# A change to a kernel

A Trainium2 kernel in Tile. Each change is traced through the code before it is run; then its result is given, and at the end why.

## The inputs

From the reference program:

~~~python
D_MODEL = 1024
BATCH = 1
SEQ = 512
DEPTH = 1
CHUNK = 64
HEAD_DIM = 64
D_A = 384
HEADS_A = D_A // HEAD_DIM
D_B = 256
HEADS_B = D_B // HEAD_DIM
D_C = 384
HEADS_C = D_C // HEAD_DIM
D_MIX = D_A + D_B + D_C
IN_COLS = 2 * D_A + 3 * D_B + 2 * D_C
CONV_A_WIDTH = 31
CONV_B_WIDTH = 3
SG_BLOCK = 128
PEER_HEADS = 8
D_KEY = 256
N_KEYS = 128
N_EXPERTS = N_KEYS * N_KEYS
TOPK = 16
PEER_BLOCK = 128
PLE_DIM = 256
EPS = 1e-6
DEPTH_2 = 2
N_MIXERS = 2
N_GLA = (DEPTH_2 + 1) // 2
N_MLA = DEPTH_2 // 2
GLA_HEADS = 4
GLA_DK = D_MODEL // 2 // GLA_HEADS
GLA_DV = D_MODEL // GLA_HEADS
GLA_GATE_RANK = 16
GLA_TAU = 16.0
GLA_CHUNK = 64
MLA_HEADS = 8
MLA_NOPE = 128
MLA_ROPE = 64
MLA_VDIM = 128
MLA_Q_RANK = 384
MLA_KV_RANK = 256
ROPE_THETA = 10000.0
Q_BLOCK = 128
D_FF = -(-8 * D_MODEL // (3 * 256)) * 256
_drawn_inputs = setup_inputs
def setup_inputs(seed=0):
    out = dict(first_inputs(seed))
    for name, value in second_inputs(seed + 1).items():
        if name != "x":
            out[name + "_2"] = value
    return out
def setup_inputs(seed=0):
    import zlib
    import numpy as np
    out = dict(_drawn_inputs(seed))
    spreads = {}
    factors = {'conv_a_b': 2.802,
     'ln_a_b': 6.004,
     'ln_c_g': 4.249,
     'ln_c_b': 8.0,
     'g_ffn': 4.868,
     'g_ple': 5.77,
     'norm_mix_2': 2.954,
     'norm_ffn_2': 3.144,
     'gla_g_out_2': 5.14,
     'mla_g_q_2': 8.0,
     'mla_g_kv_2': 8.0,
     'final_norm_2': 2.829}
    for name, (base, spread) in spreads.items():
        noise = np.random.default_rng([zlib.crc32(name.encode()), seed]).standard_normal(out[name].shape)
        drawn = base * np.exp(spread * noise) if base else spread * noise
        out[name] = __import__('jax').numpy.asarray(drawn.astype(out[name].dtype))
    for name, factor in factors.items():
        out[name] = (out[name] * factor).astype(out[name].dtype)
    return out
~~~

## The kernel

This version passes the check below. Parts that the changes do not touch are left out, as marked.

~~~python
from contextlib import ExitStack, contextmanager
import numpy as np
import concourse.bass as bass
import concourse.tile as tile
from concourse import mybir
from concourse.masks import make_identity
F32 = mybir.dt.float32
F32R = mybir.dt.float32r
BF16 = mybir.dt.bfloat16
I32 = mybir.dt.int32
U32 = mybir.dt.uint32
AF = mybir.ActivationFunctionType
ALU = mybir.AluOpType
AX = mybir.AxisListType
PSUM = bass.MemoryType.PSUM
DRAM = bass.MemoryType.DRAM
P = 128
S = 512
NT = S // P
# ... lines 20 to 25 stand in the diff
TOPK = 16
ROWS = [16 // (i + 1) for i in range(16)]
NCAND = sum(ROWS)
E2 = 128
GE = 4
# ... lines 31 to 35 left out
GH = 4
GCH = 64
LEVELS = (32, 16, 8, 4, 2, 1)
FULL = slice(0, S)
HALVES = (slice(0, S // 2), slice(S // 2, S))
HS = S // 2
EARLY = 4
MH = 8
# ... lines 44 to 50 stand in the diff
]
COFF = {}
_o = 0
for _n, _w in COLS:
    COFF[_n] = (_o, _w)
# ... lines 56 to 70 stand in the diff
        o = (u % self.ub) * P
# ... lines 72 to 78 stand in the diff
        self.gen = self.make(self.hs, sl)
        next(self.gen)
    def step(self):
        next(self.gen, None)
    def ready(self):
        if not self.hs:
            self.start(HALVES[0])
            self.step()
            self.step()
            self.start(HALVES[1])
        return self
def run(gen):
    for _ in gen:
        pass
def weave(gens, fill=(), every=1):
    gens, fill, n = list(gens), list(fill), 0
    while gens or fill:
        gens = [g for g in gens if next(g, g) is not g]
        n += 1
        if fill and (n % every == 0 or not gens):
            fill.pop(0)()
class Net:
    def __init__(self, ctx, tc, A):
        self.ctx, self.tc, self.nc, self.A = ctx, tc, tc.nc, A
# ... lines 103 to 109 left out
        self.np = pool("np", 1)
        self.mp = pool("mp", 4)
        self.pp = pool("pp", 1, space=PSUM)
        self.dp = pool("dp", 1, space=DRAM)
        self.ident = self.cp.tile([P, P], F32, tag="ident", name="ident")
# ... lines 115 to 124 left out
    def col(self, name, i, n=1):
        o = COFF[name][0] + i
        return self.cols[:, o : o + n]
    def g(self, dt=F32, name="g"):
        return self.gp.tile([P, S], dt, tag="g", name=self.nm(name))
    @contextmanager
    def phase(self, name):
        with self.tc.tile_pool(name=name, bufs=1) as pool:
            before, self.xp = self.xp, pool
            yield pool
            self.xp = before
    def e(self, tag, bufs, dt=F32):
        return self.xp.tile([P, S], dt, tag=tag, name=self.nm(tag), bufs=bufs)
    def small(self, w, dt=F32, tag="sm", bufs=4):
        return self.mp.tile([P, w], dt, tag=f"{tag}{w}", name=self.nm(tag), bufs=bufs)
    def ps(self, tag="mm", bufs=4):
# ... lines 141 to 151 stand in the diff
            c = slice(o, min(o + chunk, w))
            nc.scalar.copy(h[:, c], raw[:, c])
            nc.gpsimd.tensor_tensor(lo[:, c], raw[:, c], h[:, c].bitcast(F32), ALU.subtract)
        return h, lo
    def split(self, src, tag=None, bufs=1, tags=None):
        nc = self.nc
        if tags is not None:
            h, lo = (self.e(t, b, F32R) for t, b in tags)
        else:
            new = (lambda n: self.g(F32R, n)) if tag is None else (lambda n: self.e(tag + n, bufs, F32R))
            h, lo = new("h"), new("l")
        nc.scalar.copy(h, src)
        nc.vector.tensor_tensor(lo, src, h.bitcast(F32), ALU.subtract)
        return h, lo
    def mm3(self, out, w, x, start, stop):
        nc = self.nc
        nc.tensor.matmul(out, w[0], x[0], start=start, stop=False)
        nc.tensor.matmul(out, w[0], x[1], start=False, stop=False)
        nc.tensor.matmul(out, w[1], x[0], start=False, stop=stop)
    def proj(self, st, u0, xs, sl=FULL):
        out = self.ps()[:, : sl.stop - sl.start]
        for k, (h, lo) in enumerate(xs):
            self.mm3(out, st.unit(u0 + k), (h[:, sl], lo[:, sl]), k == 0, k == len(xs) - 1)
        return out
    def proj_out(self, st, xs, late, add, then=None, steps=iter(()), done=None):
        nk = KD // 2
        for n in range(KD):
            add(n, self.proj(st, n * nk, xs), FULL)
            next(steps, None)
        run(steps)
        self.proj_halves(st, KD * nk, late, add, then, done)
    def proj_halves(self, st, u0, xs, add, then=None, done=None):
        for sl in HALVES:
            for n in range(KD):
                add(n, self.proj(st, u0 + n * len(xs), xs, sl), sl)
                if then is not None and sl.start and n in (1, 4):
                    then.step()
            if done is not None:
# ... lines 190 to 213 stand in the diff
                    nc.vector.tensor_tensor(acc, acc, q, ALU.add)
            out.append((acc, q))
        return out
    def sums(self, sq, ss=None):
        n = len(sq) * HS // P
        ss = self.psm()[:, :n] if ss is None else ss
        for t in range(n):
            acc, q = sq[t * P // HS]
            c = slice(t * P % HS, t * P % HS + P)
            self.nc.tensor.matmul(ss[:, t : t + 1], acc[:, c], self.ones, start=True, stop=False)
            self.nc.tensor.matmul(ss[:, t : t + 1], q[:, c], self.ones, start=False, stop=True)
# ... lines 225 to 242 stand in the diff
        rb = self.psm()[:, :w]
        for t in range(w // P):
            self.nc.tensor.transpose(
# ... lines 246 to 260 stand in the diff
        yield
        r = self.rsqrt(self.sums(sq), dim, (sl.stop - sl.start) // P)
        yield
        then(self.spread(r, sl))
    def normed(self, X, g, rb, hs, sl=FULL, sh=None):
        nc = self.nc
        for k, (h, lo) in enumerate(hs):
            for o in range(sl.start, sl.stop, HS):
# ... lines 269 to 277 left out
                else:
                    nc.scalar.activation(h[:, c], t, AF.Identity, bias=sh(k))
                    nc.vector.scalar_tensor_tensor(lo[:, c], t, sh(k), h[:, c].bitcast(F32), ALU.add, ALU.subtract)
    def scaled_split(self, x, g, tags=None):
        nc = self.nc
        h, lo = (self.g(F32R, n) for n in "hl") if tags is None else (self.e(t, b, F32R) for t, b in tags)
        nc.scalar.activation(h, x, AF.Copy, scale=g)
# ... lines 285 to 296 stand in the diff
        blk = self.col("blk", 0, 2)
        w = 2 * NT
        def stats(tiles):
            ss = self.psm()
            for c, y in enumerate(tiles):
                for t in range(NT):
                    o = c * w + 2 * t
# ... lines 304 to 325 stand in the diff
            out(o)
    def mixers(self, X, then=None):
        def add(n, p, sl):
            self.nc.vector.tensor_tensor(X[n][:, sl], X[n][:, sl], p, ALU.add)
        with self.phase("mx") as mx:
            ys, late, steps = self.mix(X, mx)
            self.proj_out(Stream(self, "w_out"), ys, late, add, then, steps)
# ... lines 333 to 345 stand in the diff
        nc.scalar.copy(rs, self.spread(rc))
        wsT = mx.tile([P, 6, P], F32, tag="wsT", name="wsT")
        nc.sync.dma_start(wsT, self.A["w_sT"])
# ... lines 349 to 364 stand in the diff
        yp = []
# ... lines 366 to 384 stand in the diff
        vp = [self.ps()[:, :384] for _ in range(NT)]
        for k0 in range(0, KD, KD // 2):
            for t in range(NT):
# ... lines 388 to 396 stand in the diff
            nc.vector.tensor_tensor(h6(v), h6(v), m[:, :, None].to_broadcast([P, 6, 64]), ALU.add)
            q = self.g(name="sq")
# ... lines 399 to 416 stand in the diff
            for k in range(1, 3):
# ... lines 418 to 454 stand in the diff
        g = lambda k: self.col("g_ffn", k)
        return Prep(self, lambda hs, sl: self.norm(X, D, lambda rb: self.normed(X, g, rb, hs, sl), sl))
    def peer(self, X, pre=None):
        nc, tc = self.nc, self.tc
        act_d = self.dp.tile([SPILL // GE, P, GE, S], F32, tag="act_d", name="act_d")
        g_d = self.dp.tile([S // GB, P, E2, GB], F32, tag="g_d", name="g_d")
        v3 = lambda a: a.rearrange("p (b t) -> p b t", t=GB)
        with self.phase("pk") as pk:
            a4_ = lambda: pk.tile([P, GE, S], F32, tag="a4", name=self.nm("a4"), bufs=2)
            pre = (pre or self.peer_norm(X)).ready()
# ... lines 465 to 495 left out
            with tc.tile_pool(name="pr", bufs=1) as pr:
# ... lines 497 to 515 left out
    def route(self, pre, pr, fill):
# ... lines 517 to 525 left out
        st = Stream(self, "w_q")
        qs, todo = {}, list(range(EARLY, 2 * HP))
        def evict(n, p, sl):
# ... lines 529 to 550 left out
        def pairs(h, V, I):
# ... lines 552 to 575 left out
            for t in range(NT):
                eq = pr.tile([P, NCAND, TOPK], BF16, tag="eq", name=self.nm("eq"), bufs=2)
                nc.vector.tensor_tensor(eq, i50, cb[:, t, None, :].to_broadcast([P, NCAND, TOPK]), ALU.is_equal)
                ws.append(pr.tile([P, NCAND, TOPK], F32, tag="w", name=self.nm("w"), bufs=NT))
# ... lines 580 to 584 left out
        for h in range(HP):
            V = pr.tile([P, NT, 2, TOPK], F32, tag="V", name=self.nm("V"), bufs=2)
            I = pr.tile([P, NT, 2, TOPK], U32, tag="I", name=self.nm("I"), bufs=2)
# ... lines 588 to 595 left out
        mx = self.small(NT * HP, tag="gm")
# ... lines 597 to 601 left out
        rc = self.small(NT * HP, tag="gr")
# ... lines 603 to 614 left out
        for _ in range(4):
            next(fill, None)
        outs = []
        for src, dt in ((e1f, BF16), (e2f, BF16), (vals.rearrange("p t h k -> p (t h k)"), F32)):
# ... lines 619 to 671 left out
                p = self.ps("gg", 2)
# ... lines 673 to 682 left out
    def ple(self, X, then=None):
        nc = self.nc
        with self.phase("pl"):
# ... lines 686 to 690 left out
            g = lambda k: self.col("g_ple", k)
            half = KD // 2
            xs = [self.scaled_split(X[k], g(k)) for k in range(half)]
            late = [(self.e("x", KD, F32R), self.e("x", KD, F32R)) for k in range(half)]
            st, se = Stream(self, "w_pg"), Stream(self, "w_pe")
            pe, part = [], []
            rs = self.e("rs", 1)
            def scale(rb):
# ... lines 699 to 711 stand in the diff
            def add(n, p, sl):
                if sl == FULL:
                    nc.vector.tensor_tensor(part[n], p, rs, ALU.mult)
                    return
                t = self.e("pg", 4)[:, sl]
                nc.vector.tensor_tensor(t, part[n][:, sl], p, ALU.add)
                nc.scalar.activation(t, t, AF.Sigmoid)
                nc.gpsimd.tensor_tensor(t, t, pe[n][:, sl], ALU.mult)
                late_.append((n, t, sl))
                if len(late_) > 2:
                    last(*late_.pop(0))
# ... lines 723 to 729 stand in the diff
        c = ad.tile([P, D], F32, tag="c", name="c")
        nc.sync.dma_start(c, self.A["c"].to_broadcast([P, D]))
        nc.scalar.activation(c, c, AF.Silu)
        for i in range(96):
            w = ad.tile([P, D], F32, tag="w", name=self.nm("aw"), bufs=2)
            nc.sync.dma_start(w, self.A["ada_w"][i])
            nc.vector.tensor_tensor_reduce(w, w, c, 1.0, 0.0, ALU.mult, ALU.add, self.mod[:, i : i + 1])
        nc.vector.tensor_tensor(self.mod, self.mod, self.col("ada_b", 0, 96), ALU.add)
# ... lines 738 to 755 left out
    def modulate(self, X, i, j):
# ... lines 757 to 759 left out
        return Prep(self, lambda hs, sl: self.norm(X, D, lambda rb: self.normed(X, g, rb, hs, sl, sh), sl))
    def gate_add(self, X, i, j):
        o = 48 * i + 24 * j + 16
        def add(n, p, sl):
            x = X[n][:, sl]
            self.nc.vector.scalar_tensor_tensor(x, p, self.mod[:, o + n : o + n + 1], x, ALU.mult, ALU.add)
# ... lines 766 to 771 stand in the diff
            for k in range(KD):
                q = self.np.tile([P, HS], F32, tag="sq", name=self.nm("sq"), bufs=5)
                nc.scalar.activation(q, X[k][:, sl], AF.Square)
                if k == 0:
                    sq, sg = q, self.np.tile([P, HS], F32, tag="m", name=self.nm("sg"), bufs=3)
                    nc.vector.tensor_scalar(sg, q, self.gf2[:, k : k + 1], None, ALU.mult)
                else:
                    nc.vector.scalar_tensor_tensor(sg, q, self.gf2[:, k : k + 1], sg, ALU.mult, ALU.add)
                    if k < KD - 1:
                        nc.vector.tensor_tensor(sq, sq, q, ALU.add)
            yield
            ss = self.psm()[:, : 2 * n]
            self.sums([(sq, q)], ss[:, :n])
            for t in range(n):
                nc.tensor.matmul(
# ... lines 787 to 804 stand in the diff
            self.proj_out(Stream(self, "gla_w_out"), ys, late, self.gate_add(X, 0, 0), then, steps)
    def gla_mix(self, pre, gl):
        nc = self.nc
        hs = pre.hs
# ... lines 809 to 812 left out
        wl, wlh, wll = self.e("o", 4), self.e("o", 4, F32R), self.e("o", 4, F32R)
# ... lines 814 to 818 left out
        sq, sv, sr = Stream(self, "gla_w_qk"), Stream(self, "gla_w_v"), Stream(self, "gla_w_r")
        qk = [None] * 2 * GH
        b = []
        vt = [[None, None] for _ in range(NT)]
        rs, os_, ys = [None] * 2 * GH, [None] * GH, []
        def evict(n, p, sl=FULL):
# ... lines 825 to 827 left out
        def qk_(n):
            return lambda: evict(n, self.proj(sq, n * KD, hs))
        vp = []
        def v_(n, half):
            def f():
                if half == 0:
                    vp[:] = [self.ps() for _ in range(NT)]
                for t, p in enumerate(vp):
                    sl = slice(t * P, (t + 1) * P)
                    for kk in range(half * KD // 2, (half + 1) * KD // 2):
                        w = sv.unit(n * 32 + 4 * kk, 4)
                        self.mm3(p, (hs[kk][0][:, sl], hs[kk][1][:, sl]), w, kk == 0, kk == KD - 1)
                    if half:
                        vt[t][n] = self.e("v", 8)
                        nc.scalar.copy(vt[t][n], p)
            return f
        def r_(n):
            def f():
                p = self.proj(sr, n * KD, hs)
# ... lines 847 to 860 stand in the diff
            nc.tensor.matmul(z, wg[:16, h * P : (h + 1) * P], glr[:16], start=True, stop=True)
            bg = self.col("gla_b_gate", h)
            b.append(self.e(f"h{h}", 4))
            lm.append(self.e("v", 8))
            nc.scalar.activation(b[h], z, AF.Abs, bias=bg)
            nc.vector.tensor_scalar(lm[h], z, bg, 0.0, ALU.add, ALU.min)
        for a in b:
            nc.scalar.activation(a, a, AF.Exp, scale=-1.0)
        for a in b:
            nc.scalar.activation(a, a, AF.Ln, bias=1.0)
        for a, m in zip(b, lm):
# ... lines 872 to 877 stand in the diff
        def chain(h):
            return self.gla_chain(gl, h, at[h], qk[2 * h + 1], b[h], el[h], vt, os_)
        def gate(h):
            o = os_[h]
            def then(rb):
                for dv in range(2):
                    nc.vector.scalar_tensor_tensor(o[dv], o[dv], self.col("gla_g_out", dv), rb, ALU.mult, ALU.mult)
                    nc.vector.tensor_tensor(o[dv], o[dv], rs[2 * h + dv], ALU.mult)
                    ys.append(self.split(o[dv], tags=((f"h{h}", 4), (f"h{h}", 4))))
            return self.norm(o, 256, then)
        def after(h, nxt):
# ... lines 889 to 895 stand in the diff
        weave([gate(1), chain(2)], [r_(4), r_(5)], 2)
        weave([gate(2), chain(3)], [r_(6), r_(7)], 2)
        late = []
        def rest():
            yield from gate(3)
            late.extend(ys[4:])
        return ys[:4], late, rest()
# ... lines 903 to 946 left out
        nc.scalar.activation(d, d, AF.Exp, scale=1.0 / 16)
# ... lines 948 to 950 left out
        nc.scalar.activation(bh, bh, AF.Exp, scale=1.0 / 16)
# ... lines 952 to 961 left out
        op = [self.ps("gg", 2), self.ps("gg", 2)]
# ... lines 963 to 1032 left out
        nc.scalar.activation(t, ang, AF.Sin, scale=0.5)
# ... lines 1034 to 1045 left out
    def mla(self, X, pre=None, then=None):
        with self.phase("ml") as ml:
            ys = self.mla_mix((pre or self.modulate(X, 1, 0)).ready(), ml)
            self.proj_out(Stream(self, "mla_w_out"), ys[:4], ys[4:], self.gate_add(X, 1, 0), then)
    def mla_mix(self, pre, ml):
        nc = self.nc
        st, sv, su = Stream(self, "mla_w_in"), Stream(self, "mla_w_v"), Stream(self, "mla_w_up", 13)
        lat = {}
        def evict(n, p, sl=FULL):
# ... lines 1055 to 1060 left out
        steps = self.norm(
# ... lines 1062 to 1077 left out
        steps = self.norm(lq, 384, lambda rb: self.normed(lq, lambda k: self.col("mla_g_q", k), rb, cq))
# ... lines 1079 to 1091 left out
        qr, qn, kn, ops, ys = {}, {}, {}, {}, []
# ... lines 1093 to 1101 left out
        def probs(j):
# ... lines 1103 to 1111 left out
            mx, sm, rc = (self.small(1, tag=t) for t in ("mx", "smx", "rcx"))
# ... lines 1113 to 1120 left out
        def turned(j, pe):
            n = j % NT + 1
            tp = self.psm()
            for k in range(n):
                ks = slice(k * P, (k + 1) * P)
                nc.tensor.transpose(tp[:, ks], pe[:, ks], self.ident)
            ph, pl = self.g(F32R, "ph"), self.g(F32R, "pl")
            n *= P
            nc.scalar.copy(ph[:, :n], tp[:, :n])
            nc.vector.tensor_tensor(pl[:, :n], tp[:, :n], ph[:, :n].bitcast(F32), ALU.subtract)
            return ph, pl
        def weighed(j, ph, pl):
            h, i = divmod(j, NT)
            sl = slice(i * P, (i + 1) * P)
            hsl = slice((h % 4) * P, (h % 4 + 1) * P)
            if i == 0:
                ops[h] = self.ps("gg", 2)
            for k in range(i + 1):
                ks = slice(k * P, (k + 1) * P)
                v = vh[k][h // 4]
                self.mm3(ops[h][:, sl], (v[0][:, hsl], v[1][:, hsl]), (ph[:, ks], pl[:, ks]), k == 0, k == i)
            if i == NT - 1:
                ys.append(self.split(ops.pop(h), "y", KD))
        k_nope(0)
        q_rope(0)
# ... lines 1146 to 1152 stand in the diff
                if h < MH:
                    if j % NT == 0 and h % 2 == 0:
                        q_rope(h)
                    elif j % NT == 1:
# ... lines 1157 to 1168 stand in the diff
            self.ffn_(X, i, pre, then)
    def ffn_(self, X, i, pre, then):
        nc = self.nc
        pre = (pre or self.modulate(X, i, 1)).ready()
        si = Stream(self, f"ffn_w_in{i}")
        add = self.gate_add(X, i, 1)
        gs, sg = [None] * FT, {}
        def evict(n, p, sl=FULL):
# ... lines 1177 to 1198 left out
    def output(self, X, out, pre=None):
        pre = (pre or self.ending(X, out)).ready()
        pre.step()
        pre.step()
    def ending(self, X, out):
        nc = self.nc
        def f(hs, sl):
            sq = self.squares(X, sl)
            ts = []
            for k in range(KD):
                ts.append(self.g(name="xg")[:, sl])
                nc.gpsimd.tensor_scalar(ts[k], X[k][:, sl], self.col("final_norm", k), None, ALU.mult)
            yield
            r = self.rsqrt(self.sums(sq), D, HS // P)
            yield
            for q in range(KD // 4):
                for j in range(HS // P):
                    tp = self.ps()
                    for k in range(4):
                        x = ts[4 * q + k][:, j * P : (j + 1) * P]
                        nc.tensor.transpose(tp[:, k * P : (k + 1) * P], x, self.ident)
                    o = self.g(name="o")
                    if j:
                        nc.vector.tensor_scalar(o, tp, r[:, j : j + 1], None, ALU.mult)
                    else:
                        nc.scalar.activation(o, tp, AF.Copy, scale=r[:, j : j + 1])
                    i = sl.start // P + j
                    nc.sync.dma_start(out[i * P : (i + 1) * P, q * S : (q + 1) * S], o)
        return Prep(self, f)
def body(tc, A, out):
    with ExitStack() as ctx:
        net = Net(ctx, tc, A)
        X = net.load_x("xT")
# ... lines 1232 to 1245 left out
def _units(w):
    k, n = w.shape
    return np.ascontiguousarray(w.reshape(k // P, P, n // P, P).transpose(2, 0, 1, 3)).reshape(-1, P, P)
# ... lines 1249 to 1252 left out
def _units_early(w):
    u = _units(w)
    n = EARLY * w.shape[0] // P
    first = u[:n].reshape(EARLY, -1, P, P).swapaxes(0, 1).reshape(n, P, P)
    return np.concatenate([first, u[n:]], 0)
def _units_parts(w):
    h = w.shape[0] // 2
    return np.concatenate([_units(w[:h]), _units(w[h:])], 0)
def _blocks(u, ub=UB):
    n = u.shape[0] // ub
    return np.ascontiguousarray(u.reshape(n, ub, P, P).transpose(0, 2, 1, 3)).reshape(n, P, ub * P)
def _constants():
# ... lines 1265 to 1271 left out
    masks[:, MASKS - 1, :] = np.where(i <= j, 0.0, -1.0e30)
    blk = np.stack([p < 64, p >= 64], 1).astype(np.float32)
    return inv[(p % 64) // 2][:, None], np.where(p % 2 == 0, -1.0, 1.0).astype(np.float32)[:, None], blk, masks
def _layout(I):
    inv, sign, blk, masks = _constants()
# ... lines 1277 to 1282 stand in the diff
        "mla_g_kv": c(I["mla_g_kv_2"]), "final_norm": c(I["final_norm_2"]), "ada_b": c(I["ada_b_2"]),
        "conv_a_w": I["conv_a_w"][0].reshape(31, 3, P).transpose(2, 1, 0).reshape(P, 93),
        "conv_b_w": I["conv_b_w"][0].reshape(3, 2, P).transpose(2, 1, 0).reshape(P, 6),
        "inv_freq": inv, "sign": sign, "blk": blk,
    }
    A = {"cols": np.concatenate([cols[n].reshape(P, w) for n, w in COLS], 1), "masks": masks}
    A["xT"] = I["x"][0].T.reshape(KD, P, S)
    A["pT"] = I["p"][0, 0].T.reshape(2, P, S)
# ... lines 1291 to 1305 stand in the diff
    A["keysT"] = I["sub_keys"][0].reshape(2 * HP, P, P).transpose(2, 0, 1)
    u = I["expert_u"][0].reshape(P, E2 // 2, 2, KD, P)
    A["expert_u"] = np.ascontiguousarray(u.transpose(1, 4, 2, 3, 0)).reshape(E2 // 2, P, UB * P)
    nb = UB // GE
    v = I["expert_v"][0].reshape(P, E2 // GE, GE, KD // nb, nb, P)[:, ORDER]
    A["expert_v"] = np.ascontiguousarray(v.transpose(1, 3, 0, 4, 2, 5)).reshape(-1, P, UB * P)
    A["w_pg"] = _blocks(_units_parts(I["w_pg"][0]))
# ... lines 1313 to 1340 left out
        for c, n, ub in zip("abc", FFN, (FFN[0], 2 * FFN[1], UB)):
# ... lines 1342 to 1344 left out
def kernel(**inputs):
# ... lines 1346 to 1349 left out
    A = {
# ... lines 1351 to 1358 left out
~~~

## The check

Each version is built for the chip and then run in the instruction-level simulator with its race detector on. The run must end, and the outputs must be finite and agree with the reference within bounds. A version can fail by a data race, a semaphore race, a deadlock, NaN or inf, wrong values, a read of memory that it has not written, or a refusal by the build. The simulator fills memory that was never written with NaN and refuses most reads of bytes that still belong to an earlier tile. Tile gives a tile its slot at its first write; tiles of one tag take their slots in the order in which the code first writes them, while other ready work may be reordered; a deadlock over slots is found when the kernel is built.

## Change 1, to the kernel above

~~~diff
--- before.py
+++ after.py
@@ -20,6 +20,7 @@
 D = 1024
 KD = D // P
 EPS = 1e-6
+SQ = 64.0 / 9
 UB = 16
 NEG = -3.0e38
 HP = 8
@@ -44,7 +45,7 @@
 FT = 22
 FFN = (11, 7, 4)
 COLS = [
-    ("g_mix", 8), ("conv_a_b", 3), ("ln_a_g", 3), ("ln_a_b", 3),
+    ("g_mix", 8), ("conv_a_b", 3), ("ln_a_g", 3), ("ln_a_b", 3), ("ln_c_g", 3), ("ln_c_b", 3),
     ("g_ffn", 8), ("g_ple", 8), ("g_final", 8), ("norm_mix", 16), ("norm_ffn", 16), ("gla_b_gate", 4),
     ("gla_g_out", 2), ("mla_g_q", 3), ("mla_g_kv", 2), ("final_norm", 8), ("ada_b", 96),
     ("conv_a_w", 93), ("conv_b_w", 6), ("inv_freq", 1), ("sign", 1), ("blk", 2),
@@ -56,15 +57,19 @@
     _o += _w
 NCOL = _o
 MASKS = 8
-POOL_TAPS = 5
 NMASK = MASKS * P
 class Stream:
     def __init__(self, net, name, ub=UB, chunk=8, loads=1):
-        self.net, self.ap, self.ub, self.chunk, self.loads, self.have = net, net.A[name], ub, chunk, loads, {}
+        self.net, self.ap, self.w, self.chunk, self.loads = net, net.A[name], ub * P, chunk * P, loads
+        self.ub, self.raw, self.have = ub, {}, {}
+    def fetch(self, b):
+        if b not in self.raw and b not in self.have:
+            self.raw[b] = self.net.load(self.ap[b], self.w, self.loads)
     def block(self, b):
         if b not in self.have:
+            self.fetch(b)
             self.have = {k: v for k, v in self.have.items() if k >= b - 1}
-            self.have[b] = self.net.load_split(self.ap[b], self.ub * P, self.chunk * P, self.loads)
+            self.have[b] = self.net.load_split(self.raw.pop(b), self.w, self.chunk)
         return self.have[b]
     def unit(self, u, n=1):
         h, lo = self.block(u // self.ub)
@@ -72,7 +77,7 @@
         return h[:, o : o + n * P], lo[:, o : o + n * P]
 class Prep:
     def __init__(self, net, make):
-        self.net, self.make, self.hs, self.gen = net, make, [], iter(())
+        self.net, self.make, self.hs, self.gen, self.later = net, make, [], iter(()), []
     def start(self, sl):
         if not self.hs:
             self.hs.extend((self.net.g(F32R, "h"), self.net.g(F32R, "l")) for _ in range(KD))
@@ -141,11 +146,13 @@
         return self.pp.tile([P, S], F32, tag=tag, name=self.nm(tag), bufs=bufs)
     def psm(self):
         return self.ps("sm", 2)
-    def load_split(self, src, w, chunk, loads):
-        nc = self.nc
+    def load(self, src, w, loads):
         raw = self.sp.tile([P, UB * P], F32, tag="raw", name=self.nm("raw"), bufs=3)
         for o in range(0, w, w // loads):
-            nc.sync.dma_start(raw[:, o : o + w // loads], src[:, o : o + w // loads])
+            self.nc.sync.dma_start(raw[:, o : o + w // loads], src[:, o : o + w // loads])
+        return raw
+    def load_split(self, raw, w, chunk):
+        nc = self.nc
         h = self.sp.tile([P, UB * P], F32R, tag="wh", name=self.nm("wh"))
         lo = self.sp.tile([P, UB * P], F32R, tag="wl", name=self.nm("wl"))
         for o in range(0, w, chunk):
@@ -190,24 +197,28 @@
                 done(sl)
             if then is not None:
                 then.start(sl)
-    def early(self, st, pre, evict):
+    def early(self, st, pre, evict, more=None):
         for sl in HALVES:
             ps = [self.ps()[:, :HS] for _ in range(EARLY)]
             for k, (h, lo) in enumerate(pre.hs):
                 for o in range(EARLY):
                     self.mm3(ps[o], st.unit(EARLY * k + o), (h[:, sl], lo[:, sl]), k == 0, k == KD - 1)
+                if more is not None:
+                    more(k, sl)
                 if sl.start == 0 and k in (1, 4):
                     pre.step()
             for o in range(EARLY):
                 evict(o, ps[o], sl)
-    def squares(self, xs, sl=FULL):
+    def squares(self, xs, sl=FULL, pin=False):
         nc = self.nc
         out = []
         for o in range(sl.start, sl.stop, HS):
             acc = None
             for k, x in enumerate(xs):
                 q = self.np.tile([P, HS], F32, tag="sq", name=self.nm("sq"), bufs=5)
-                nc.scalar.activation(q, x[:, o : o + HS], AF.Square)
+                ins = nc.scalar.activation(q, x[:, o : o + HS], AF.Square)
+                if pin:
+                    self.tc.keep_in_program_order(ins)
                 if acc is None:
                     acc = q
                 elif k < len(xs) - 1:
@@ -225,18 +236,21 @@
         return ss
     def rsqrt(self, ss, dim, w=NT):
         ms = self.small(w, tag="ms")
-        self.nc.vector.tensor_scalar(ms, ss[:, :w], 1.0 / dim, EPS, ALU.mult, ALU.add)
+        self.nc.vector.tensor_scalar(ms, ss[:, :w], SQ / dim, SQ * EPS, ALU.mult, ALU.add)
         return self.inv_sqrt(ms, w)
     def inv_sqrt(self, ms, w):
         v = self.nc.vector
-        y, a = (self.small(w, tag=t) for t in ("ry", "ra"))
+        y, a, b = (self.small(w, tag=t, bufs=n) for t, n in (("ry", 4), ("ra", 2), ("rb", 2)))
         yi = y.bitcast(I32)
         v.tensor_scalar(yi, ms.bitcast(I32), 1, None, ALU.logical_shift_right)
         v.tensor_scalar(yi, yi, -1.0, float(0x5F3759DF), ALU.mult, ALU.add)
-        for _ in range(3):
-            v.tensor_tensor(a, y, y, ALU.mult)
-            v.scalar_tensor_tensor(a, a, -0.5, ms, ALU.mult, ALU.mult)
-            v.scalar_tensor_tensor(y, a, 1.5, y, ALU.add, ALU.mult)
+        v.tensor_tensor(a, y, y, ALU.mult)
+        v.tensor_tensor(a, a, ms, ALU.mult)
+        v.scalar_tensor_tensor(b, a, -10.0 / 3, a, ALU.add, ALU.mult)
+        v.scalar_tensor_tensor(y, b, 5.0, y, ALU.add, ALU.mult)
+        v.tensor_tensor(a, y, y, ALU.mult)
+        v.scalar_tensor_tensor(a, a, -0.5 / SQ, ms, ALU.mult, ALU.mult)
+        v.scalar_tensor_tensor(y, a, 1.5, y, ALU.add, ALU.mult)
         return y
     def spread(self, r, sl=FULL):
         w = sl.stop - sl.start
@@ -246,15 +260,16 @@
                 rb[:, t * P : (t + 1) * P], r[:, t : t + 1].to_broadcast([P, P]), self.ident
             )
         return rb
-    def spread_heads(self, r):
-        nc = self.nc
+    def heads_rows(self, r):
         e = self.g(name="sh")
-        nc.vector.tensor_copy(
+        self.nc.vector.tensor_copy(
             e.rearrange("p (g c) -> p g c", c=64), r[:, : 2 * NT, None].to_broadcast([P, 2 * NT, 64])
         )
+        return e
+    def turned(self, e):
         rb = self.ps("gg", 2)
         for t in range(NT):
-            nc.tensor.transpose(rb[:, t * P : (t + 1) * P], e[:, t * P : (t + 1) * P], self.ident)
+            self.nc.tensor.transpose(rb[:, t * P : (t + 1) * P], e[:, t * P : (t + 1) * P], self.ident)
         return rb
     def norm(self, xs, dim, then, sl=FULL):
         sq = self.squares(xs, sl)
@@ -285,12 +300,12 @@
         nc.vector.scalar_tensor_tensor(lo, x, g, h.bitcast(F32), ALU.mult, ALU.subtract)
         return h, lo
     def load_x(self, name):
-        self.first = Stream(self, "w_in", 12, 6, 2)
+        self.first = Stream(self, "w_in", 12, 4, 3)
         xs = [self.g(name="x") for _ in range(KD)]
-        self.nc.scalar.dma_start(xs[0], self.A[name][0])
-        self.first.block(0)
-        for k in range(1, KD):
-            self.nc.scalar.dma_start(xs[k], self.A[name][k])
+        for k in range(KD):
+            self.nc.sync.dma_start(xs[k], self.A[name][k])
+            if k % 3 == 0:
+                self.first.fetch(k // 3)
         return xs
     def group_ln(self, ys, lng, lnb, func, out):
         nc = self.nc
@@ -304,22 +319,25 @@
                     nc.tensor.matmul(ss[:, o : o + 2], y[:, t * P : (t + 1) * P], blk, start=True, stop=True)
             return ss
         n = len(ys) * w
+        rows = lambda r: [self.heads_rows(r[:, c * w : (c + 1) * w]) for c in range(len(ys))]
         m = self.small(n, tag="lm")
         nc.vector.tensor_scalar(m, stats(ys)[:, :n], 1.0 / 64, None, ALU.mult)
+        es = rows(m)
         yield
         yc, q = [], []
         for c, y in enumerate(ys):
-            mb = self.spread_heads(m[:, c * w : (c + 1) * w])
+            mb = self.turned(es[c])
             yc.append(self.g(name="yc"))
             nc.vector.tensor_tensor(yc[c], y, mb, ALU.subtract)
             q.append(self.g(name="sq"))
             nc.scalar.activation(q[c], yc[c], AF.Square)
         yield
         yield
-        r = self.rsqrt(stats(q), 64, n)
+        es = rows(self.rsqrt(stats(q), 64, n))
+        yield
         yield
         for c in range(len(ys)):
-            rb = self.spread_heads(r[:, c * w : (c + 1) * w])
+            rb = self.turned(es[c])
             o = self.g(name="ln")
             nc.vector.scalar_tensor_tensor(o, yc[c], self.col(lng, c), rb, ALU.mult, ALU.mult)
             nc.scalar.activation(o, o, func, bias=self.col(lnb, c))
@@ -333,13 +351,13 @@
     def mix(self, X, mx):
         nc = self.nc
         st = self.first
-        xs, first = [], [self.ps() for _ in range(4)] + [self.ps("gg", 2) for _ in range(2)]
+        xs, first = [], [self.ps() for _ in range(EARLY)]
         for k in range(KD):
             xs.append(self.scaled_split(X[k], self.col("g_mix", k)))
             if k == KD - 2:
-                sq = self.squares(X)
-            for n in range(6):
-                self.mm3(first[n], st.unit(6 * k + n), xs[k], k == 0, k == KD - 1)
+                sq = self.squares(X, pin=True)
+            for n in range(EARLY):
+                self.mm3(first[n], st.unit(EARLY * k + n), xs[k], k == 0, k == KD - 1)
             if k == KD - 2:
                 rc = self.rsqrt(self.sums(sq), D)
         rs = self.e("rs", 1)
@@ -349,16 +367,17 @@
         nc.vector.memset(wsT[64:P, :, 0:64], 0.0)
         bs = mx.tile([P, 3, P], F32, tag="bs", name="bs")
         nc.sync.dma_start(bs, self.A["b_s"])
-        lng = mx.tile([P, 2, 384], F32, tag="lng", name="lng")
-        nc.sync.dma_start(lng, self.A["ln_c"].to_broadcast([P, 2, 384]))
-        u = 6 * KD
-        def z(tag, bufs):
+        one = mx.tile([P, 64], F32, tag="one", name="one")
+        nc.vector.memset(one, 1.0)
+        u = EARLY * KD
+        def prod():
             nonlocal u
             if first:
-                p = first.pop(0)
-            else:
-                p = self.proj(st, u, xs)
-                u += KD
+                return first.pop(0)
+            u += KD
+            return self.proj(st, u - KD, xs)
+        def z(tag, bufs):
+            p = prod()
             o = self.e(tag, bufs)
             nc.vector.tensor_tensor(o, p, rs, ALU.mult)
             return o
@@ -366,19 +385,28 @@
         for c in range(3):
             g = z("za", 3)
             nc.scalar.activation(g, g, AF.Sigmoid)
-            v = z("za", 3)
+            nc.gpsimd.tensor_tensor(g, g, rs, ALU.mult)
             y = mx.tile([P, 30 + S], F32, tag="yp", name=self.nm("yp"), bufs=3)
             nc.gpsimd.memset(y[:, :30], 0.0)
-            nc.vector.tensor_tensor(y[:, 30:], v, g, ALU.mult)
+            nc.vector.tensor_tensor(y[:, 30:], prod(), g, ALU.mult)
             yp.append(y)
         ya = []
         for c in range(3):
-            a, a2 = self.e("ca", 3), self.e("ca2", 3)
+            a = self.e("ca", 3)
             w = lambda k, c=c: self.col("conv_a_w", 31 * c + k)
             tap = lambda k, c=c: yp[c][:, k : k + S]
-            nc.scalar.activation(a2, tap(0), AF.Identity, bias=self.col("conv_a_b", c), scale=w(0))
-            ya.append((a, a2, w, tap))
-        uz = [z("zu", 3) for c in range(3)]
+            nc.scalar.activation(a, tap(0), AF.Identity, bias=self.col("conv_a_b", c), scale=w(0))
+            ya.append((a, w, tap))
+        w1 = self.psm()
+        for c in range(3):
+            for h in range(2):
+                nc.tensor.matmul(
+                    w1[64 * h : 64 * h + 64, c * P : (c + 1) * P], one, wsT[:, 2 * c + h, :], start=True, stop=True
+                )
+        for c in range(3):
+            nc.vector.scalar_tensor_tensor(
+                bs[:, c, :], w1[:, c * P : (c + 1) * P], self.col("ln_c_b", c), bs[:, c, :], ALU.mult, ALU.add
+            )
         vt = []
         h6 = lambda a: a.rearrange("p (h c) -> p h c", c=64)
         var = self.small(6 * NT, tag="vv")
@@ -388,9 +416,10 @@
                 sl = slice(t * P, (t + 1) * P)
                 for k in range(k0, k0 + KD // 2):
                     self.mm3(vp[t], (xs[k][0][:, sl], xs[k][1][:, sl]), st.unit(u + 3 * k, 3), k == 0, k == KD - 1)
+        u += 3 * KD
         for t, p in enumerate(vp):
             v = mx.tile([P, 384], F32, tag="vt", name=self.nm("vt"), bufs=NT)
-            nc.vector.tensor_scalar(v, p, rc[:, t : t + 1], None, ALU.mult)
+            nc.scalar.activation(v, p, AF.Copy, scale=rc[:, t : t + 1])
             m = self.small(6, tag="vm")
             nc.vector.tensor_reduce(m, h6(v), AX.X, ALU.add)
             nc.vector.tensor_scalar(m, m, -1.0 / 64, None, ALU.mult)
@@ -399,18 +428,22 @@
             nc.scalar.activation(q[:, :384], v, AF.Square)
             nc.vector.tensor_reduce(var[:, 6 * t : 6 * t + 6], h6(q[:, :384]), AX.X, ALU.add)
             vt.append(v)
+        uz = []
+        for c in range(3):
+            uz.append(self.e("zu", 3))
+            nc.scalar.copy(uz[c], prod())
+            nc.gpsimd.tensor_tensor(uz[c], uz[c], rs, ALU.mult)
         r = self.rsqrt(var, 64, 6 * NT)
         for t in range(NT):
             rb = r[:, 6 * t : 6 * t + 6, None].to_broadcast([P, 6, 64])
             nc.vector.tensor_tensor(h6(vt[t]), h6(vt[t]), rb, ALU.mult)
-            nc.gpsimd.tensor_tensor(vt[t], vt[t], lng[:, 0, :], ALU.mult)
-            nc.gpsimd.tensor_tensor(vt[t], vt[t], lng[:, 1, :], ALU.add)
-        u += 3 * KD
-        def short(c):
-            cg, xb, bg = (z("zb", 4) for _ in range(3))
+        def short(c, between=lambda: None):
+            cg, xb = z("zb", 4), z("zb", 4)
             y = mx.tile([P, 2 + S], F32, tag="yq", name=self.nm("yq"), bufs=1)
             nc.gpsimd.memset(y[:, :2], 0.0)
             nc.gpsimd.tensor_tensor(y[:, 2:], cg, xb, ALU.mult)
+            between()
+            bg = z("zb", 4)
             a = self.e("cb", 2)
             w = lambda k: self.col("conv_b_w", 3 * c + k)
             nc.vector.tensor_scalar(a, y[:, 0:S], w(0), None, ALU.mult)
@@ -418,37 +451,35 @@
                 nc.vector.scalar_tensor_tensor(a, y[:, k : k + S], w(k), a, ALU.mult, ALU.add)
             nc.gpsimd.tensor_tensor(a, a, bg, ALU.mult)
             return a
-        ys = [self.split(short(0))]
-        for c in range(3):
-            mp = self.psm()
-            for h in range(2):
-                for t in range(NT):
-                    nc.tensor.matmul(
-                        mp[64 * h : 64 * h + 64, t * P : (t + 1) * P],
-                        vt[t][:, c * P + 64 * h : c * P + 64 * h + 64], wsT[:, 2 * c + h, :],
-                        start=True, stop=True,
-                    )
-            o = self.e("sg", 3)
-            nc.vector.tensor_tensor(
-                o.rearrange("p (t i) -> p t i", t=NT), mp.rearrange("p (t i) -> p t i", t=NT),
-                bs[:, c, None, :].to_broadcast([P, NT, P]), ALU.add,
-            )
-            nc.gpsimd.tensor_tensor(o, o, uz[c], ALU.mult)
-            ys.append(self.split(o))
+        sg = []
+        def spatial():
+            for c in range(3):
+                mp = self.psm()
+                for h in range(2):
+                    for t in range(NT):
+                        nc.tensor.matmul(
+                            mp[64 * h : 64 * h + 64, t * P : (t + 1) * P],
+                            vt[t][:, c * P + 64 * h : c * P + 64 * h + 64], wsT[:, 2 * c + h, :],
+                            start=True, stop=True,
+                        )
+                o = self.e("sg", 3)
+                nc.vector.scalar_tensor_tensor(
+                    o.rearrange("p (t i) -> p t i", t=NT), mp.rearrange("p (t i) -> p t i", t=NT),
+                    self.col("ln_c_g", c), bs[:, c, None, :].to_broadcast([P, NT, P]), ALU.mult, ALU.add,
+                )
+                nc.gpsimd.tensor_tensor(o, o, uz[c], ALU.mult)
+                sg.append(o)
         free = [(("za", 3), ("za", 3)), (("zu", 3), ("zu", 3)), (("zb", 4), ("zb", 4)), (("zb", 4), ("zb", 4))]
         late = []
         out = lambda o: late.append(self.split(o, tags=free[len(late)]))
-        out(short(1))
+        ys = [self.split(short(0))]
+        b1 = short(1, spatial)
+        ys += [self.split(o) for o in (sg[0], sg[1], b1)]
+        out(sg[2])
         done = []
-        for a, a2, w, tap in ya:
-            for k in range(1, POOL_TAPS):
-                t = self.e("ct", 2)
-                nc.gpsimd.tensor_tensor(t, tap(k), w(k).to_broadcast([P, S]), ALU.mult)
-                nc.gpsimd.tensor_tensor(a2, a2, t, ALU.add)
-            nc.vector.tensor_scalar(a, tap(POOL_TAPS), w(POOL_TAPS), None, ALU.mult)
-            for k in range(POOL_TAPS + 1, 31):
+        for a, w, tap in ya:
+            for k in range(1, 31):
                 nc.vector.scalar_tensor_tensor(a, tap(k), w(k), a, ALU.mult, ALU.add)
-            nc.vector.tensor_tensor(a, a, a2, ALU.add)
             done.append(a)
         return ys, late, self.group_ln(done, "ln_a_g", "ln_a_b", AF.Silu, out)
     def peer_norm(self, X):
@@ -699,13 +730,12 @@
                 nc.scalar.copy(rs, rb)
                 self.normed(X[half:], lambda k: g(half + k), rb, late)
             steps = self.norm(X, D, scale)
+            next(steps)
             for n in range(KD):
                 p = self.proj(se, n * 2, ps_)
                 pe.append(self.e("pe", KD))
                 nc.scalar.copy(pe[n], p)
                 part.append(self.e("part", KD))
-                if n % 2:
-                    next(steps, None)
             late_ = []
             def last(n, t, sl):
                 nc.vector.tensor_tensor(X[n][:, sl], X[n][:, sl], t, ALU.add)
@@ -723,7 +753,7 @@
             def done(sl):
                 while late_:
                     last(*late_.pop(0))
-            self.proj_out(st, xs, late, add, then, done=done)
+            self.proj_out(st, xs, late, add, then, steps, done)
     def ada(self, ad):
         nc = self.nc
         self.mod = self.cp.tile([P, 96], F32, tag="mod", name="mod")
@@ -766,6 +796,7 @@
         return add
     def between(self, X):
         gf = lambda k: self.col("g_final", k)
+        row = []
         def f(hs, sl):
             nc = self.nc
             n = HS // P
@@ -787,18 +818,24 @@
                     ss[:, n + t : n + t + 1], sg[:, t * P : (t + 1) * P], self.ones, start=True, stop=True
                 )
             ms = self.small(2 * n, tag="ms")
-            nc.vector.tensor_scalar(ms[:, :n], ss[:, :n], 1.0 / D, EPS, ALU.mult, ALU.add)
+            nc.vector.tensor_scalar(ms[:, :n], ss[:, :n], SQ / D, SQ * EPS, ALU.mult, ALU.add)
             nc.vector.tensor_scalar(ms[:, n:], ms[:, :n], EPS, None, ALU.mult)
-            nc.vector.scalar_tensor_tensor(ms[:, n:], ss[:, n:], 1.0 / D, ms[:, n:], ALU.mult, ALU.add)
+            nc.vector.scalar_tensor_tensor(ms[:, n:], ss[:, n:], SQ / D, ms[:, n:], ALU.mult, ALU.add)
             y = self.inv_sqrt(ms, 2 * n)
             yield
             sh = lambda k: self.mod[:, k : k + 1]
             self.normed(X, lambda k: self.gsf[:, k : k + 1], self.spread(y[:, n:], sl), hs, sl, sh)
-            rb = self.spread(y[:, :n], sl)
-            for k in range(KD):
-                x = X[k][:, sl]
-                nc.vector.scalar_tensor_tensor(x, x, gf(k), rb, ALU.mult, ALU.mult)
-        return Prep(self, f)
+            if sl.start == 0:
+                row.append(self.g(name="rb"))
+            rb = row[0][:, sl]
+            nc.scalar.copy(rb, self.spread(y[:, :n], sl))
+            def own():
+                for k in range(KD):
+                    x = X[k][:, sl]
+                    nc.vector.scalar_tensor_tensor(x, x, gf(k), rb, ALU.mult, ALU.mult)
+            pre.later.append(own)
+        pre = Prep(self, f)
+        return pre
     def gla(self, X, pre=None, then=None):
         with self.phase("gl") as gl:
             ys, late, steps = self.gla_mix((pre or self.modulate(X, 0, 0)).ready(), gl)
@@ -847,14 +884,19 @@
                 rs[n] = self.e("r", 4)
                 nc.scalar.activation(rs[n], p, AF.Silu)
             return f
-        self.early(sq, pre, evict)
-        p = self.ps()
-        for k in range(KD):
+        zp = []
+        def low(k, sl):
+            if k == 0:
+                zp.append(self.psm()[:16, :HS])
             c = slice(k * 16, k * 16 + 16)
-            self.mm3(p[:16], (wlh[:, c], wll[:, c]), hs[k], k == 0, k == KD - 1)
+            self.mm3(zp[-1], (wlh[:, c], wll[:, c]), (hs[k][0][:, sl], hs[k][1][:, sl]), k == 0, k == KD - 1)
+        self.early(sq, pre, evict, low)
         glr = self.e("v", 8)
-        nc.scalar.copy(glr[:16], p[:16])
+        for z, sl in zip(zp, HALVES):
+            nc.scalar.copy(glr[:16, sl], z)
         qk_(4)()
+        for f in pre.later:
+            f()
         lm = []
         for h in range(GH):
             z = self.psm()
@@ -872,6 +914,7 @@
             nc.vector.tensor_tensor(m, m, a, ALU.subtract)
             nc.vector.tensor_tensor_scan(a, rm, m, 0.0, ALU.mult, ALU.add)
         qk_(5)()
+        qk_(6)()
         at, el = [None] * GH, [None] * GH
         def decay(h):
             return self.gla_decay(h, b[h], qk[2 * h], qk[2 * h + 1], masks, at, el)
@@ -889,7 +932,7 @@
             yield from gate(h)
             yield
             yield from chain(nxt)
-        weave([decay(0)], [qk_(6), qk_(7), v_(0, 0)], 2)
+        weave([decay(0)], [qk_(7), v_(0, 0)], 2)
         weave([decay(1)], [v_(0, 1), v_(1, 0)], 3)
         weave([decay(2), chain(0)], [v_(1, 1), r_(0), r_(1)], 2)
         weave([decay(3), after(0, 1)], [r_(2), r_(3)], 3)
@@ -1146,7 +1189,7 @@
         q_nope(0)
         n = MH * NT
         pes, pts = {}, {}
-        for j in range(n + 2):
+        for j in range(n + 3):
             if j < n:
                 pes[j] = probs(j)
                 h = j // NT + 1
@@ -1157,12 +1200,12 @@
                         k_nope(h)
                     elif j % NT == 2:
                         q_nope(h)
-            if 0 <= j - 1 < n:
-                pts[j - 1] = turned(j - 1, pes.pop(j - 1))
-            if j - 2 >= 0:
-                if j - 2 == 4 * NT:
+            if 0 <= j - 2 < n:
+                pts[j - 2] = turned(j - 2, pes.pop(j - 2))
+            if j - 3 >= 0:
+                if j - 3 == 4 * NT:
                     run(values(1))
-                weighed(j - 2, *pts.pop(j - 2))
+                weighed(j - 3, *pts.pop(j - 3))
         return ys
     def ffn(self, X, i, pre=None, then=None):
         with self.phase("ff"):
@@ -1277,6 +1320,7 @@
     c = lambda a: np.asarray(a, np.float32).reshape(-1, P).T
     cols = {
         "g_mix": c(I["g_mix"]), "conv_a_b": c(I["conv_a_b"]), "ln_a_g": c(I["ln_a_g"]), "ln_a_b": c(I["ln_a_b"]),
+        "ln_c_g": c(I["ln_c_g"]), "ln_c_b": c(I["ln_c_b"]),
         "g_ffn": c(I["g_ffn"]), "g_ple": c(I["g_ple"]),
         "g_final": c(I["g_final"]), "norm_mix": c(I["norm_mix_2"]), "norm_ffn": c(I["norm_ffn_2"]),
         "gla_b_gate": c(I["gla_b_gate_2"]), "gla_g_out": c(I["gla_g_out_2"]), "mla_g_q": c(I["mla_g_q_2"]),
@@ -1291,15 +1335,14 @@
     w = I["w_in"][0]
     t = lambda o, i: w[:, o + i * P : o + (i + 1) * P]
     order = [t(o, c) for c in range(3) for o in (384, 0)]
-    order += [t(1536, c) for c in range(3)]
+    u = _units(np.concatenate([t(1536, c) for c in range(3)], 1))
     v = np.ascontiguousarray(w[:, 1920:].reshape(KD, P, 3, P).transpose(0, 2, 1, 3)).reshape(-1, P, P)
     after = [t(o, c) for c in range(2) for o in (1024, 1280, 768)]
-    first = _units(np.concatenate(order[:6], 1)).reshape(6, KD, P, P).swapaxes(0, 1).reshape(-1, P, P)
-    rest = [_units(np.concatenate(order[6:], 1)), v, _units(np.concatenate(after, 1))]
-    A["w_in"] = _blocks(np.concatenate([first] + rest, 0), 12)
-    A["ln_c"] = np.stack([I["ln_c_g"][0], I["ln_c_b"][0]])[None]
+    A["w_in"] = _blocks(
+        np.concatenate([_units_early(np.concatenate(order, 1)), v, u, _units(np.concatenate(after, 1))], 0), 12
+    )
     w = I["w_out"][0]
-    A["w_out"] = _blocks(_units_parts(np.concatenate([w[384:512], w[640:1024], w[512:640], w[0:384]], 0)))
+    A["w_out"] = _blocks(_units_parts(np.concatenate([w[384:512], w[640:896], w[512:640], w[896:1024], w[0:384]], 0)))
     A["w_sT"] = I["w_s"][0].transpose(2, 0, 1)
     A["b_s"] = np.repeat(I["b_s"][0].reshape(3, 2, P), 64, 1).transpose(1, 0, 2)
     A["w_q"] = _blocks(_units_early(I["w_q"][0]))
~~~

### Trace

1. The diff, hunk by hunk.
 - `SQ`, `COLS`: a constant, and two column groups of 3 added to `cols`.
 - `Stream`/`load`/`load_split`: DMA (`fetch`) separated from splitting (`block`), tag `raw`, 3 slots.
 - `Prep.later`: a list.
 - `early`: a callback `more`. `squares`: `pin`.
 - `rsqrt`/`inv_sqrt`: a new iteration, small tag `rb`.
 - `heads_rows`/`turned`: `spread_heads` cut in two. `group_ln`: rows made earlier, one yield more.
 - `load_x`: x on the sync queue, blocks 0 to 2 prefetched.
 - `mix`: `first` of 4, units reordered, `ln_c` folded into `bs`, conv taps on one engine, spatial step moved.
 - `ple`: one `next(steps)`, then `steps` given to `proj_out`.
 - `between`: scaling of X deferred through `row` (tag `g`) and `own`.
 - `gla_mix`: low-rank gate inside `early`, in PSUM tag `sm`. `qk_(6)` moved.
 - `mla_mix`: pipeline one stage deeper.
 - Layout: `ln_c_g`/`ln_c_b` columns, `w_in` and `w_out` order.

2. Does the new inverse root give 1/sqrt? With m' = SQ·m and y ≈ 1/sqrt(m'), a = y²m', b = (a − 10/3)a, and y(b + 5) is 8/3 of the third-order step (3/8)y(5 − 10a/3 + a²). Since sqrt(64/9) = 8/3, the result is 1/sqrt(m). The last step uses `-0.5 / SQ` times m', which is −0.5·y²·m. In `between`, `ms[:, n:]` is `ms[:, :n]` times EPS plus `SQ / D` times the sum, so both halves carry SQ. The scaling agrees everywhere printed.

3. Do the `w_in` units match? Six early columns give 48 units, the first 32 ordered 4k + n by `_units_early`. `self.mm3(first[n], st.unit(EARLY * k + n), ...)` with k = 0, 4, 7 reads units from 0, 16 and 28, in blocks 0, 1 and 2. Columns 4 and 5 are units 32..47 through `self.proj(st, u - KD, xs)`. Then u = 48, and `st.unit(u + 3 * k, 3)` covers 48..71 with no triple crossing a 12-unit block. u becomes 72, the three `uz` columns take 72..95 and the two `short` calls 96..143, as `[_units_early(...), v, u, _units(after)]` lays them.

4. Is there room in `raw`? `fetch` is called for k = 0, 3, 6, so three tiles for three slots, and `load_split(self.raw.pop(b), ...)` reads each. Load slices are 1536/3 = 512 columns. Whether anything between `load_x` and `mixers` takes a fourth `raw` stands in left-out lines of `body`.

5. Is the `ln_c` fold right? `w1[64h.., c*P..]` is `one`ᵀ·`wsT[:, 2c+h, :]`, the sum over positions repeated on 64 partitions. `bs` becomes w1·ln_c_b + bs, and the spatial product is multiplied by `ln_c_g`. That equals applying gain and bias before the matmul. The matmuls with `start=True` never accumulate, so clearing bits in the bank, which the Trainium skill's PSUM page states per bank and quadrant, destroys no data. One PSUM input per vector instruction holds too.

6. Does the `w_out` order follow `ys`? `ys` is short0, sg0, sg1, short1 and `late` is sg2, then the three conv tiles. The rows 384:512, 640:896, 512:640, 896:1024, 0:384 say the same, split at 512.

7. `gla_mix`: `sm` has 2 slots. `zp[0]` holds one from k = 0 of the first half until `nc.scalar.copy(glr[:16, sl], z)`. At k = 1 and 4 `pre.step()` takes the other for `ss`, then for each `spread`, every one consumed before the next. `zp[1]` follows in the second half. No third is held, so no slot cycle here.

8. `between`: `row` is appended when `sl.start == 0`, and the first half's third trip precedes the second's. `own` runs in `for f in pre.later`, before any gated addition into X. One extra `g` tile lives beside X (8) and hs (16), 25 in all. The passing `mix` took X 8, xs 16 and `q` from the same pool, 25, so 25 likely fits.

9. `ple`: who writes `rs` before it is read? `rs = self.e("rs", 1)`, and its printed writer is in `scale`: `nc.scalar.copy(rs, rb)`. `scale` is the `then` of `self.norm(X, D, scale)`. That generator runs squares up to its first `yield`; on the second `next` it does `r = self.rsqrt(self.sums(sq), ...)` and yields; on the third it does `then(self.spread(r, sl))`. Before the change, `if n % 2: next(steps, None)` ran for n = 1, 3, 5, 7, four calls, so `scale` had been traced before `proj_out`.

10. Now only `next(steps)` precedes, which runs squares. The `pe` loop advances nothing. `proj_out` runs `add(n, self.proj(st, n * nk, xs), FULL)` and only afterwards `next(steps, None)`.
 - n = 0: `add(0)` takes the `sl == FULL` branch, `nc.vector.tensor_tensor(part[n], p, rs, ALU.mult)`, reading `rs`. Then the second `next`: sums and rsqrt.
 - n = 1: `add(1)` reads `rs` again. Then the third `next`: `scale` writes `rs`.
 - n = 2 to 7: `add` reads a written `rs`.
 So two instructions read `rs` ahead of its first write in program order.

11. Could dependency tracking turn this round? Tile draws its edges from access history: at `add(0)` there is no earlier writer of `rs`, so no read-after-write edge exists. The later copy instead becomes a write after those reads. The mixers' `rs` is another tile in another phase pool. Lines 686 to 690 stand before `rs` is created and cannot write it. No printed line fills `rs` earlier, and `late` is not at fault, since `run(steps)` ends before `proj_halves`.

12. Remaining places. `group_ln` has five yields, eight `next` calls are available and `run(steps)` finishes the rest. Its `es` tiles are read in the following stages by `turned`. In `mla_mix`, j runs to n + 2, `turned` takes j − 2 and `weighed` j − 3, so every index is consumed; the slot count of the `probs` tiles is left out. `keep_in_program_order` is not defined in the printed lines.

13. Weighing. The `rs` fault is met on every schedule, since it lies in the traced order itself. The tile has no written bytes, and by the slot rule no slot, when `add(0)` and `add(1)` use it. Either the builder or the simulator would refuse such a read; a slot cycle or NaN in `part` would be another face of the same fault, and less likely as its name. The open points in steps 4 and 12 are only possible. The forecast is a failure by a read of memory that was never written.

Verdict before the run: it reads memory that it has not written, or goes out of bounds (chance of passing: 4 in 100).

### Result

The version read memory that it had not written, or went out of bounds.

~~~text
RuntimeError: Attempt to read data for sbuf tensor rs2285_14989 (id: 1700) accessed memory that's potentially conflicting with
  - aw2262_14934 (line 764, 
~~~

## Trying a fix

Steps 9 to 11 found this fault. The refused tile `rs2285_14989` is the `rs` of `ple`; line 764 belongs to `aw2262_14934`, the weight tile that `ada` allocates, whose bytes `rs` likely reuses. The message is cut there. The repair needs no `rs` before `run(steps)` ends.

~~~diff
--- before.py
+++ after.py
@@ -742,8 +742,9 @@
             def add(n, p, sl):
                 if sl == FULL:
-                    nc.vector.tensor_tensor(part[n], p, rs, ALU.mult)
+                    nc.scalar.copy(part[n], p)
                     return
                 t = self.e("pg", 4)[:, sl]
-                nc.vector.tensor_tensor(t, part[n][:, sl], p, ALU.add)
+                nc.gpsimd.tensor_tensor(t, part[n][:, sl], rs[:, sl], ALU.mult)
+                nc.vector.tensor_tensor(t, t, p, ALU.add)
                 nc.scalar.activation(t, t, AF.Sigmoid)
                 nc.gpsimd.tensor_tensor(t, t, pe[n][:, sl], ALU.mult)
~~~

The full-width `add` now only copies PSUM into `part`. The first reads of `rs` come in `proj_halves`, after `scale` has been traced, so they wait for its copy. The sum stays part times `rs` plus the already normalised late product. No tile is added, and the new multiply has only SBUF operands. What remains is a fault in `between`, `gla_mix` or `mla_mix` that the stop hid; their printed order looks sound. Chance of passing: 87 in 100.

The patched version passed the check.

The run confirms that no read of `rs` is left ahead of its write, and that the rest of the change passes; the patched version was not run on a chip. The patch cures the fault and keeps `steps` in `proj_out`. It gives up scaling while `part` leaves PSUM, for one more multiply per half and column block. Waiting until `run(steps)` ends is more than needed: the third `next` already writes `rs`. By the printed code, two further advances in the `pe` loop would also serve; that form was not run.

## Why change 1 failed

The check's rule decides the case: the simulator refuses most reads of bytes that still belong to an earlier tile, and a tile gets its slot only at its first write. Before the change, the four `next` calls in the `pe` loop traced `scale` ahead of `proj_out`, which protected the multiplies.

A chip would be harmed (not run): the code puts both reads ahead of the write, so `part[0]` and `part[1]` would be scaled by leftover bytes.

The trace in hindsight. The forecast was right. Steps 9 and 10 decided it, by counting the advances, and step 11 closed the way out through dependency tracking.

One entry of step 1 is not exact: the conv taps are not all on one engine, since tap 0 stays on `nc.scalar.activation` and taps 1 to 30 run on `nc.vector`. Nothing in the forecast rests on it.

Steps 4 and 12 named left-out lines, and step 8's `g` pool size is not printed either. The message settles the choice in step 13 between the builder and the simulator: the simulator refused the read. The patched version passes with the change's other lines kept, so in the simulator the doubts about `raw`, the `probs` slots and `keep_in_program_order` came to nothing.

To carry over. When a generator's advances are moved from an earlier loop into one that also consumes its result, count which `next` performs the write and which trip makes the first read, including whether the loop body reads before it advances.
